# Start of the first layer: order and halving of the opening weight loads, modulation sums, transposes and first products

A Trainium2 kernel in Tile, reviewed for correctness before it was run.

## The reference

~~~python
import jax
import jax.numpy as jnp
from jax import lax
import numpy as np
D_MODEL = 2048
BATCH = 1
SEQ = 512
DEPTH = 2
N_MIXERS = 2
N_RET_LAYERS = (DEPTH + 1) // 2
N_MLA_LAYERS = DEPTH // 2
EPS = 1e-6
ROPE_BASE = 10000.0
BLOCK = 128
RET_HEADS = 8
RET_DK = D_MODEL // RET_HEADS
RET_DV = 2 * RET_DK
RET_WIDTH = RET_HEADS * RET_DV
RET_QK = RET_HEADS * RET_DK
RET_IN = 2 * RET_QK + 2 * RET_WIDTH
MLA_HEADS = 16
MLA_NOPE = 128
MLA_ROPE = 64
MLA_V = 128
MLA_Q_RANK = 512
MLA_KV_RANK = 512
MLA_WIDTH = MLA_HEADS * MLA_V
MLA_IN = MLA_Q_RANK + MLA_KV_RANK + MLA_ROPE + MLA_WIDTH
kernel_name = "hybrid_retention_mla_adaln"
def rmsnorm(x, g):
    xf = x.astype(jnp.float32)
    y = xf * lax.rsqrt(jnp.mean(xf * xf, axis=-1, keepdims=True) + EPS)
    return (y * g.astype(jnp.float32)).astype(x.dtype)
def rope(x, pos):
    d = x.shape[-1]
    inv_freq = ROPE_BASE ** (-jnp.arange(0, d, 2, dtype=jnp.float32) / d)
    ang = pos.astype(jnp.float32)[:, :, None, None] * inv_freq
    cos = jnp.cos(ang).astype(x.dtype)
    sin = jnp.sin(ang).astype(x.dtype)
    x1, x2 = x[..., : d // 2], x[..., d // 2:]
    return jnp.concatenate([x1 * cos - x2 * sin, x2 * cos + x1 * sin], axis=-1)
def chunkwise_retention(q, k, v):
    B, S, H, _ = q.shape
    nc = S // BLOCK
    log_gamma = jnp.log1p(-jnp.exp2(-5.0 - jnp.arange(H, dtype=jnp.float32)))
    idx = jnp.arange(BLOCK, dtype=jnp.float32)
    diff = idx[:, None] - idx[None, :]
    d_intra = jnp.where(diff >= 0, jnp.exp(log_gamma[:, None, None] * jnp.maximum(diff, 0.0)), 0.0)
    xi = jnp.exp(log_gamma[:, None] * (idx + 1.0))[None, :, :, None]
    zeta = jnp.exp(log_gamma[:, None] * (BLOCK - 1.0 - idx))[None, :, :, None]
    chunk_decay = jnp.exp(log_gamma * BLOCK)[None, :, None, None]
    def to_chunks(t):
        return t.astype(jnp.float32).reshape(B, nc, BLOCK, H, t.shape[-1]).transpose(1, 0, 3, 2, 4)
    def step(state, inp):
        qi, ki, vi = inp
        scores = jnp.einsum('bhnd,bhmd->bhnm', qi, ki) * d_intra
        inner = jnp.einsum('bhnm,bhmv->bhnv', scores, vi)
        cross = jnp.einsum('bhnd,bhdv->bhnv', qi, state) * xi
        state = state * chunk_decay + jnp.einsum('bhmd,bhmv->bhdv', ki, vi * zeta)
        return state, inner + cross
    state0 = jnp.zeros((B, H, q.shape[-1], v.shape[-1]), jnp.float32)
    _, out = lax.scan(step, state0, (to_chunks(q), to_chunks(k), to_chunks(v)))
    return out.transpose(1, 0, 3, 2, 4).reshape(B, S, H, v.shape[-1])
def retention_branch(h, pos, w_in, gn_g, w_out):
    B, S, _ = h.shape
    proj = h @ w_in
    q, k, v, g = jnp.split(proj, [RET_QK, 2 * RET_QK, 2 * RET_QK + RET_WIDTH], axis=-1)
    q = rope(q.reshape(B, S, RET_HEADS, RET_DK), pos)
    k = rope(k.reshape(B, S, RET_HEADS, RET_DK), pos) * (RET_DK ** -0.5)
    v = v.reshape(B, S, RET_HEADS, RET_DV)
    y = chunkwise_retention(q, k, v)
    mu = jnp.mean(y, axis=-1, keepdims=True)
    var = jnp.mean(jnp.square(y - mu), axis=-1, keepdims=True)
    y = (y - mu) * lax.rsqrt(var + EPS)
    y = (y.reshape(B, S, RET_WIDTH) * gn_g.astype(jnp.float32)).astype(h.dtype)
    return (jax.nn.silu(g) * y) @ w_out
def causal_block_attention(q, k, v):
    B, S, H, dq = q.shape
    nb = S // BLOCK
    scale = dq ** -0.5
    qb = q.reshape(B, nb, BLOCK, H, dq).transpose(1, 0, 3, 2, 4)
    kt = k.transpose(0, 2, 1, 3)
    vt = v.transpose(0, 2, 1, 3)
    key_pos = jnp.arange(S)
    def one_block(args):
        i, qi = args
        s = jnp.einsum('bhqd,bhkd->bhqk', qi, kt).astype(jnp.float32) * scale
        qpos = i * BLOCK + jnp.arange(BLOCK)
        s = jnp.where(key_pos[None, :] <= qpos[:, None], s, -1e30)
        p = jax.nn.softmax(s, axis=-1).astype(vt.dtype)
        return jnp.einsum('bhqk,bhkd->bhqd', p, vt)
    o = lax.map(one_block, (jnp.arange(nb), qb))
    return o.transpose(1, 0, 3, 2, 4).reshape(B, S, H, v.shape[-1])
def mla_branch(h, pos, w_in, q_norm_g, w_uq, kv_norm_g, w_ukv, w_out):
    B, S, _ = h.shape
    proj = h @ w_in
    cq, ckv, k_rope, g = jnp.split(
        proj, [MLA_Q_RANK, MLA_Q_RANK + MLA_KV_RANK, MLA_Q_RANK + MLA_KV_RANK + MLA_ROPE], axis=-1)
    q = (rmsnorm(cq, q_norm_g) @ w_uq).reshape(B, S, MLA_HEADS, MLA_NOPE + MLA_ROPE)
    q = jnp.concatenate([q[..., :MLA_NOPE], rope(q[..., MLA_NOPE:], pos)], axis=-1)
    kv = (rmsnorm(ckv, kv_norm_g) @ w_ukv).reshape(B, S, MLA_HEADS, MLA_NOPE + MLA_V)
    k_nope, v = kv[..., :MLA_NOPE], kv[..., MLA_NOPE:]
    k_rope = rope(k_rope[:, :, None, :], pos)
    k = jnp.concatenate([k_nope, jnp.broadcast_to(k_rope, (B, S, MLA_HEADS, MLA_ROPE))], axis=-1)
    o = causal_block_attention(q, k, v).reshape(B, S, MLA_WIDTH)
    return (jax.nn.silu(g) * o) @ w_out
def setup_inputs(seed: int = 0) -> dict:
    key = jax.random.key(seed)
    ks = jax.random.split(key, 18)
    def w(k, shape, fan_in, gain=1.0):
        return jax.random.normal(k, shape, jnp.float32) * (gain * fan_in ** -0.5)
    def gain(k, shape):
        return 1.0 + 0.05 * jax.random.normal(k, shape, jnp.float32)
    x = jax.random.normal(ks[0], (BATCH, SEQ, D_MODEL), jnp.float32)
    c = jax.random.normal(ks[1], (BATCH, D_MODEL), jnp.float32)
    start = jax.random.randint(ks[2], (BATCH, 1), 0, 1024, dtype=jnp.int32)
    positions = start + jnp.arange(SEQ, dtype=jnp.int32)[None, :]
    return {
        "x": x,
        "c": c,
        "positions": positions,
        "ada_w": w(ks[3], (DEPTH, D_MODEL, 3 * D_MODEL), D_MODEL, 0.5),
        "ada_b": 0.01 * jax.random.normal(ks[4], (DEPTH, 3 * D_MODEL), jnp.float32),
        "norm_g": gain(ks[5], (DEPTH, D_MODEL)),
        "ret_w_in": w(ks[6], (N_RET_LAYERS, D_MODEL, RET_IN), D_MODEL),
        "ret_gn_g": gain(ks[7], (N_RET_LAYERS, RET_WIDTH)),
        "ret_w_out": w(ks[8], (N_RET_LAYERS, RET_WIDTH, D_MODEL), RET_WIDTH),
        "mla_w_in": w(ks[9], (N_MLA_LAYERS, D_MODEL, MLA_IN), D_MODEL),
        "mla_q_norm_g": gain(ks[10], (N_MLA_LAYERS, MLA_Q_RANK)),
        "mla_w_uq": w(ks[11], (N_MLA_LAYERS, MLA_Q_RANK, MLA_HEADS * (MLA_NOPE + MLA_ROPE)), MLA_Q_RANK),
        "mla_kv_norm_g": gain(ks[12], (N_MLA_LAYERS, MLA_KV_RANK)),
        "mla_w_ukv": w(ks[13], (N_MLA_LAYERS, MLA_KV_RANK, MLA_HEADS * (MLA_NOPE + MLA_V)), MLA_KV_RANK),
        "mla_w_out": w(ks[14], (N_MLA_LAYERS, MLA_WIDTH, D_MODEL), MLA_WIDTH),
        "final_norm_g": gain(ks[15], (D_MODEL,)),
    }
def reference(x, c, positions, ada_w, ada_b, norm_g, ret_w_in, ret_gn_g, ret_w_out,
              mla_w_in, mla_q_norm_g, mla_w_uq, mla_kv_norm_g, mla_w_ukv, mla_w_out,
              final_norm_g):
    c_act = jax.nn.silu(c)
    for i in range(DEPTH):
        mod = (c_act @ ada_w[i] + ada_b[i])[:, None, :]
        shift, scale, gate = jnp.split(mod, 3, axis=-1)
        h = rmsnorm(x, norm_g[i]) * (1.0 + scale) + shift
        j = i // N_MIXERS
        if i % N_MIXERS == 0:
            y = retention_branch(h, positions, ret_w_in[j], ret_gn_g[j], ret_w_out[j])
        else:
            y = mla_branch(h, positions, mla_w_in[j], mla_q_norm_g[j], mla_w_uq[j],
                           mla_kv_norm_g[j], mla_w_ukv[j], mla_w_out[j])
        x = x + gate * y
    return rmsnorm(x, final_norm_g)
_drawn_inputs = setup_inputs
def setup_inputs(seed=0):
    import zlib
    import numpy as np
    out = dict(_drawn_inputs(seed))
    spreads = {}
    factors = {'ada_b': 5.757,
     'norm_g': 2.897,
     'ret_gn_g': 5.685,
     'mla_q_norm_g': 8.0,
     'mla_kv_norm_g': 8.0}
    for name, (base, spread) in spreads.items():
        noise = np.random.default_rng([zlib.crc32(name.encode()), seed]).standard_normal(out[name].shape)
        drawn = base * np.exp(spread * noise) if base else spread * noise
        out[name] = jnp.asarray(drawn.astype(out[name].dtype))
    for name, factor in factors.items():
        out[name] = (out[name] * factor).astype(out[name].dtype)
    return out
~~~

## The kernel before

This version passed the check below.

Parts that the change does not touch are left out, as marked.

~~~python
import math
from contextlib import ExitStack, contextmanager
import concourse.bass as bass
import concourse.tile as tile
from concourse import mybir
from concourse.masks import make_causal_mask, make_identity
from concourse._compat import with_exitstack
F32 = mybir.dt.float32
F32R = mybir.dt.float32r
I32 = mybir.dt.int32
AF = mybir.ActivationFunctionType
ALU = mybir.AluOpType
AX = mybir.AxisListType
P = 128
T = 512
NT = T // P
D = 2048
KD = D // P
EPS = 1e-6
RH = 8
MH = 16
def rope_frequencies(d):
# ... lines 23 to 25 left out
def shape_constants():
# ... lines 27 to 29 left out
    rot[:, 1] = np.tile(rope_frequencies(64), 4)
    rot[:, 2] = np.tile(np.repeat(np.array([-1.0, 1.0], np.float32), 32), 2)
# ... lines 32 to 62 left out
):
    nc = tc.nc
    PE, ACT, DVE, POOL = nc.tensor, nc.scalar, nc.vector, nc.gpsimd
# ... lines 66 to 68 left out
    base = ctx.enter_context(tc.tile_pool(name="base", bufs=1))
    psum = ctx.enter_context(tc.tile_pool(name="psum", bufs=4, space=bass.MemoryType.PSUM))
    dram = ctx.enter_context(tc.tile_pool(name="dram", bufs=1, space=bass.MemoryType.DRAM))
    qk_d = dram.tile([RH * T, T], F32, name="qk_d")
    v_d = dram.tile([RH * T, T], F32, name="v_d")
    g_d = dram.tile([RH * T, T], F32, name="g_d")
    x1_d = dram.tile([D, T], F32, name="x1_d")
    sg2_d = dram.tile([D, T], F32, name="sg2_d")
    o2_d = dram.tile([D, T], F32, name="o2_d")
    c_d = dram.tile([1, D], F32, name="c_d")
    def big(name, dt=F32R):
        return base.tile([P, 2, T], dt, tag="big", bufs=16, name=name)
    def k4(name, dt=F32R):
        return base.tile([P, 2, T], dt, tag="k4", bufs=8, name=name)
    def k4b(name, dt=F32R):
        return base.tile([P, 2, T], dt, tag="k4b", bufs=4, name=name)
    def tmp(name, shape=(P, T)):
        return base.tile(list(shape), F32, tag="tmp", bufs=6, name=name)
    def acc(name):
        return psum.tile([P, T], F32, tag="acc", bufs=4, name=name)
    def aux(name):
        return psum.tile([P, T], F32, tag="aux", bufs=4, name=name)
    def small(name, n=1):
        return base.tile([P, n], F32, tag="small", bufs=24, name=name)
    ident = base.tile([P, P], F32, name="ident")
    make_identity(nc, ident)
    mask = base.tile([P, P], F32, name="mask")
    make_causal_mask(nc, mask, mask_val=-1e30)
    ones = base.tile([P, P], F32, name="ones")
    DVE.memset(ones, 1.0)
    few = base.tile([P, 2 * NT], F32, name="few")
    rt, mhalf = few[:, :NT], few[:, NT:]
    DVE.memset(mhalf, -0.5)
    def rsqrt(src, n, mul, name):
        v = small(f"{name}_v", n)
        DVE.tensor_scalar(out=v, in0=src, scalar1=mul, scalar2=EPS, op0=ALU.mult, op1=ALU.add)
        r = small(f"{name}_r", n)
        POOL.tensor_tensor(out=r, in0=v, in1=mhalf[:, :n], op=ALU.pow)
        return r
    def split(src, hi, lo):
        ACT.copy(hi, src)
        DVE.tensor_sub(lo, src, hi.bitcast(F32))
    def load_w(parts, a, b, name, later=None, where=None, halved=False):
        raw = base.tile([P, a, b], F32, tag="raw", bufs=3, name=f"{name}_raw")
# ... lines 113 to 119 left out
        return hi, lo
    def rows(w, u, n, c0, cn):
        return w[u * n * P : (u + 1) * n * P, c0 : c0 + cn].rearrange("(k p) n -> p k n", p=P)
    def whole(raw):
        return raw
    def mm3(o, lhs, rhs, first, last, seeded=False):
        PE.matmul(o, lhs[0], rhs[0], start=first and not seeded, stop=False, skip_group_check=seeded)
        PE.matmul(o, lhs[0], rhs[1], start=False, stop=False, skip_group_check=seeded)
        return PE.matmul(o, lhs[1], rhs[0], start=False, stop=last, skip_group_check=seeded)
    def chunk(units, banks, lhs, rhs, evac, tail=1, order=None, seeded=False):
        nu, nb = len(units), len(banks)
        order = order or range(nb)
        def emit(w, kts, ki, b, first, last):
            mm3(banks[b], lhs(w, ki, kts[ki], b), rhs(w, ki, kts[ki], b), first, last, seeded)
        for ui, (load, kts) in enumerate(units[: nu - tail]):
# ... lines 135 to 138 left out
            for ki, b in steps:
                emit(w, kts, ki, b, ui == 0 and ki == 0, False)
            yield
        ws = [(load(), kts) for load, kts in units[nu - tail :]]
        for b in range(nb):
            for ti, (w, kts) in enumerate(ws):
                for ki in range(len(kts)):
                    emit(w, kts, ki, b, nu == tail and ti == 0 and ki == 0, ti == tail - 1 and ki == len(kts) - 1)
            evac(b, banks[b])
        yield
    def run(gen, n=None, each=None):
        i = 0
        while n is None or i < n:
            if each is not None:
                each(i)
            if next(gen, StopIteration) is StopIteration:
                return
            i += 1
# ... lines 157 to 164 left out
    vcol = base.tile([P, P + 56], F32, name="vcol")
    POOL.dma_start(vcol, vecs)
    bias_c = (vcol[:, 0:32], vcol[:, 32:64])
    norm_c = (vcol[:, 64:80], vcol[:, 80:96])
    gn_c = vcol[:, 96:128]
# ... lines 170 to 172 left out
    EVEN, ASIDE = 16, 0
    def pair_tile(pool, tag, name):
        return pool.tile([P, 2 * 1024 + EVEN], F32R, tag=tag, bufs=1, name=name)
    a_col, b_col, gate_c, ready, n_pairs = [], [], [], {}, [0]
    for i in range(3):
        ready[i] = pair_tile(base, f"pair{i}", f"pair_{i}")
        if i < 2:
            for cols, name in ((a_col, "a_col"), (b_col, "b_col"), (gate_c, "gate_c")):
                cols.append(base.tile([P, KD], F32, name=f"{name}{i}"))
    def next_pair(name):
        i = n_pairs[0] % 3
        n_pairs[0] += 1
        return ready.pop(i, None) or pair_tile(base, f"pair{i}", name)
    def parts_of(pair, shape, at):
        n = math.prod(shape[1:])
        views = [pair[:, 1024 * i + at : 1024 * i + at + n] for i in range(2)]
        return views if len(shape) == 2 else [v.rearrange("p (k n) -> p k n", k=shape[1]) for v in views]
    def two_tiles(where, shape, name, at=EVEN):
        if where is None:
            return parts_of(next_pair(name), shape, at)
        return [base.tile(list(shape), F32R, tag=t, bufs=n, name=f"{name}_{i}") for i, (t, n) in enumerate(where)]
    def modulate(i, ps_shift, ps_scale, k0, n):
        if ps_shift is not None:
            DVE.tensor_add(b_col[i][:, k0 : k0 + n], ps_shift, bias_c[i][:, k0 : k0 + n])
        if ps_scale is not None:
            s = small(f"mod{i}_{k0}", n)
            DVE.tensor_add(s, ps_scale, bias_c[i][:, KD + k0 : KD + k0 + n])
            return DVE.scalar_tensor_tensor(
                out=a_col[i][:, k0 : k0 + n], in0=s, scalar=1.0,
                in1=norm_c[i][:, k0 : k0 + n], op0=ALU.add, op1=ALU.mult,
            )
    def make_h(i, kt, src, dst):
        sc, bi = a_col[i][:, kt : kt + 1], b_col[i][:, kt : kt + 1]
        ACT.activation(dst[:, 0, :], src, AF.Identity, bias=bi, scale=sc)
        hf = tmp(f"h{i}_{kt}f")
        ACT.activation(hf, src, AF.Identity, bias=bi, scale=sc)
        return lambda: DVE.tensor_sub(dst[:, 1, :], hf, dst[:, 0, :].bitcast(F32))
    def rot(pool, name):
        return pool.tile([P, T], F32, tag="rot", bufs=2, name=name)
    def rotary_tables(cos, sin, col, signed, name, queue):
        pos_i = base.tile([P, T], I32, tag="tmp", bufs=6, name=f"{name}_pi")
# ... lines 214 to 216 left out
        DVE.tensor_copy(r, pos_i)
        DVE.tensor_scalar(out=r, in0=r, scalar1=rt[:, col : col + 1], scalar2=None, op0=ALU.mult)
        magic = 1.5 * 2.0**23
        DVE.tensor_scalar(out=k, in0=r, scalar1=1.0 / (2 * math.pi), scalar2=magic, op0=ALU.mult, op1=ALU.add)
        DVE.tensor_scalar(out=k, in0=k, scalar1=-magic, scalar2=None, op0=ALU.add)
        yield
# ... lines 223 to 227 left out
        for _ in range(4):
# ... lines 229 to 231 left out
            for q in (kh, k):
                DVE.scalar_tensor_tensor(out=r, in0=q, scalar=-part, in1=r, op0=ALU.mult, op1=ALU.add)
            yield
        lim = 3.1415925
        DVE.tensor_scalar(out=r, in0=r, scalar1=lim, scalar2=-lim, op0=ALU.min, op1=ALU.max)
        DVE.scalar_tensor_tensor(out=k, in0=r, scalar=-1.0, in1=r, op0=ALU.mult, op1=ALU.max)
        yield
        ACT.activation(sin, r, AF.Sin)
        ACT.activation(cos, k, AF.Sin, bias=rt[:, 3:4], scale=-1.0)
        if signed:
            DVE.tensor_scalar(out=sin, in0=sin, scalar1=rt[:, 2:3], scalar2=None, op0=ALU.mult)
        yield
    def head_units(w, n_units, c0, cn, name, kn=2):
        return [
            (
                lambda u=u: load_w([(whole, rows(w, u, kn, c0, cn))], kn, cn, f"{name}_{u}"),
                [u * kn + i for i in range(kn)],
            )
            for u in range(n_units)
        ]
    l0 = tc.tile_pool(name="l0", bufs=1)
    l0p = l0.__enter__()
    def qk_parts(h, u):
        return [
            (lambda raw: raw[:, :, 0:256], rows(w_ret_in, u, 2, h * 256, 256)),
            (lambda raw: raw[:, :, 256:512], rows(w_ret_in, u, 2, 2048 + h * 256, 256)),
        ]
    hT = [None] * KD
    crow = ones[:, 0:1]
    NU = KD // 2
    first_sets = {
        "qk": (4, lambda w, kt, b: (w_block(w, kt % 2, b), act_row(hT[kt]))),
        "g": (4, lambda w, kt, b: (w_block(w, kt % 2, b), act_row(hT[kt]))),
        "v": (4, lambda w, kt, b: (act_block(hT[kt], b), w_row(w, kt % 2))),
    }
    banks = {}
    partial = {}
    loaded = {}
    def first_load(kind, u):
        cn = 512
        where = (("k4b", 4), ("k4b", 4)) if kind == "g" else None
        raw = big(f"{kind}0_{u}_raw", F32) if u == 0 else base.tile(
            [P, 2, cn], F32, tag="raw", bufs=3, name=f"{kind}0_{u}_raw"
        )
        c0 = {"v": 4096, "g": 8192}.get(kind)
        for dst, src in qk_parts(0, u) if kind == "qk" else [(whole, rows(w_ret_in, u, 2, c0, cn))]:
            nc.sync.dma_start(dst(raw), src)
        def prepare():
            hl = two_tiles(where, [P, 2, cn], f"{kind}0_{u}_p")
            ACT.copy(hl[0], raw)
            loaded[kind, u] = hl
            return lambda: DVE.tensor_sub(hl[1], raw, hl[0].bitcast(F32))
        return prepare
    def load_mod(kt, s):
        aw = l0p.tile([P, D], F32, tag="aw", bufs=4, name=f"aw_{kt}_{s}")
        n = 2 if kt == 0 else 1
        for j in range(n):
            cols = slice(j * D // n, (j + 1) * D // n)
            nc.sync.dma_start(aw[:, cols], ada_t[0, s * D + kt * P : s * D + (kt + 1) * P, cols])
        return aw
    mods = {}
    mod_halves = {}
    def sum_mod(kt, s, half=None):
        aw, n = mods[kt, s], 1 if half is None else 2
        if half != 1:
            mod_halves[kt, s] = small(f"mc_{kt}_{s}", n)
        col, j = mod_halves[kt, s], half or 0
        cols = slice(j * D // n, (j + 1) * D // n)
        DVE.scalar_tensor_tensor(
            out=aw[:, cols], in0=aw[:, cols], scalar=1.0, in1=c_all[:, cols], op0=ALU.mult, op1=ALU.mult,
            accum_out=col[:, j : j + 1],
        )
        if half == 1:
            both = small(f"mc_{kt}_{s}b")
            DVE.tensor_add(both, col[:, 0:1], col[:, 1:2])
            col = both
        if half != 0:
            mods[kt, s] = col
    def make_first(kt):
        k1 = slice(kt, kt + 1)
        queued(lambda: ACT.activation(b_col[0][:, k1], mods[kt, 0], AF.Identity, bias=bias_c[0][:, k1]))
        queued(
            lambda: ACT.activation(
                a_col[0][:, k1], mods[kt, 1], AF.Identity, bias=bias1[:, k1], scale=norm_c[0][:, k1]
            )
        )
        dst, src = big(f"hT_{kt}"), xT[kt // 2][:, kt % 2, :]
        hT[kt] = dst
        sc, bi = a_col[0][:, k1], b_col[0][:, k1]
        queued(lambda: ACT.activation(dst[:, 0, :], src, AF.Identity, bias=bi, scale=sc))
        hf = tmp(f"h0_{kt}f")
        queued(lambda: ACT.activation(hf, src, AF.Identity, bias=bi, scale=sc))
        return lambda: DVE.tensor_sub(dst[:, 1, :], hf, dst[:, 0, :].bitcast(F32))
    def swap(old, new):
        if old is not None:
            partial[old] = []
            for b, ps in enumerate(banks[old]):
                keep = l0p.tile([P, T], F32, tag="part", bufs=5, name=f"part_{old}_{len(loaded)}_{b}")
                ACT.copy(keep, ps)
                partial[old].append(keep)
        banks[new] = [acc(f"{new}0_{len(loaded)}_{b}") for b in range(4)]
        for b, keep in enumerate(partial.pop(new, ())):
            ACT.copy(banks[new][b], keep)
    def products(kind, kt):
# ... lines 336 to 338 left out
    def product(kind, kt, b, late):
        lhs, rhs = first_sets[kind][1](loaded[kind, kt // 2], kt, b)
        passes = [(0, 0), (0, 1), (1, 0)]
        low = passes.pop(2 if kind == "v" else 1)
        for i, j in (low,) if late else passes:
            PE.matmul(
                banks[kind][b], lhs[i], rhs[j], start=kt == 0 and i + j == 0, stop=kt == KD - 1 and late,
                skip_group_check=True,
            )
# ... lines 348 to 352 left out
    A_, V_, T_, S_ = (getattr(mybir.EngineType, e) for e in ("Activation", "DVE", "PE", "SP"))
    @contextmanager
    def behind(*engines):
        with ExitStack() as stack:
            for e in engines:
                ins = next((i for i in reversed(nc.cur_bb.bb.instructions) if i.engine == e), None)
                if ins is not None:
                    stack.enter_context(tc.issue_after(ins))
            yield
# ... lines 362 to 364 left out
    H = T // 2
    def sums_tile(n, more):
        shape = [P, 2, 2, H]
        if n < 8:
            return base.tile(shape, F32R, tag="k4", bufs=8, name=f"sums_{n}")
        if n < 12:
            return base.tile(shape, F32R, tag="k4b", bufs=4, name=f"sums_{n}")
# ... lines 372 to 388 left out
    def staged0(name):
        f = base.tile([P, 4, H], F32, tag="k4b", bufs=4, name=name)
        return f[:, 0:2, :], f[:, 2:4, :]
    xs = [[big(f"x_{t}_{j}", F32) for j in range(2)] for t in range(NT)]
    for t in range(NT):
        for j in range(2):
            nc.sync.dma_start(
                xs[t][j], x[t * P : (t + 1) * P, j * 1024 : (j + 1) * 1024].rearrange("p (a b) -> p a b", a=2)
            )
    prepares = {}
    def load_first(kind, u):
        prepares[kind, u] = queued(first_load, kind, u)
    def load_mods(kt):
        for s in range(2):
            mods[kt, s] = queued(load_mod, kt, s)
    load_mods(0)
    load_first("v", 0)
    load_first("g", 0)
    load_mods(1)
    load_first("qk", 0)
    c_all = l0p.tile([P, D], F32, name="c_all")
    queued(ACT.dma_start, c_all[0:1, :], c)
    queued(ACT.dma_start, rt, rot_c)
    queued(ACT.activation, small("silu_first"), ones[:, 0:1], AF.Silu)
    c_ps = [acc(f"c_ps{j}") for j in range(4)]
    for j, ps in enumerate(c_ps):
        queued(PE.matmul, ps, ones[0:1, :], c_all[0:1, j * T : (j + 1) * T], True, True)
    def silu(j):
        ACT.activation(c_all[:, j * T : (j + 1) * T], c_ps[j], AF.Silu)
    bias1 = l0p.tile([P, KD], F32, name="bias1")
    ss = [small(f"x_ss_{t}", 2) for t in range(NT)]
    norm = [None] * NT
    def square(t):
        ACT.activation(k4b(f"x_sq_{t}_0", F32), xs[t][0], AF.Square, accum_out=ss[t][:, 0:1])
        DVE.scalar_tensor_tensor(
            out=k4b(f"x_sq_{t}_1", F32), in0=xs[t][1], scalar=1.0, in1=xs[t][1], op0=ALU.mult, op1=ALU.mult,
            accum_out=ss[t][:, 1:2],
        )
        s1 = small(f"x_s1_{t}")
        DVE.tensor_add(s1, ss[t][:, 0:1], ss[t][:, 1:2])
        norm[t] = rsqrt(s1, 1, 1.0 / D, f"x_{t}")
    diags = []
    def diagonal(t):
        diags.append(l0p.tile([P, P], F32, tag="diag", bufs=4, name=f"x_diag{t}"))
        DVE.tensor_scalar(out=diags[t], in0=ident, scalar1=norm[t], scalar2=None, op0=ALU.mult)
    tables_d = dram.tile([4 * P, T], F32, name="tables_d")
    ret_tables = [rot(l0p, f"ret_{n}") for n in ("cos", "sin")]
    tables = rotary_tables(*ret_tables, 0, False, "ret", ACT)
    xT = [k4(f"xT_{u}", F32) for u in range(NU)]
    xT_ps = []
    def transpose(t):
        if t == 0:
            xT_ps.extend(aux(f"xT_ps_{kt}") for kt in range(4))
        for kt in range(4):
            queued(
                PE.matmul, xT_ps[kt][:, t * P : (t + 1) * P],
                xs[t][0][:, kt // 4, (kt % 4) * P : (kt % 4 + 1) * P], diags[t], True, True,
            )
    for t in range(NT):
        queued(square, t)
        queued(silu, t)
        if t == 0:
            queued(
                lambda: DVE.scalar_tensor_tensor(
                    out=bias1, in0=bias_c[0][:, KD:], scalar=1.0, in1=norm_c[0], op0=ALU.add, op1=ALU.mult
                )
            )
        else:
            queued(diagonal, t - 1)
            transpose(t - 1)
    POOL.dma_start(c_d, c_all[0:1, :])
    queued(sum_mod, 0, 0, 0)
    queued(diagonal, NT - 1)
    transpose(NT - 1)
    for kt in range(4):
        queued(ACT.copy, xT[kt // 2][:, kt % 2, :], xT_ps[kt])
    x_r = aux("x_r")
    for t in range(NT):
        queued(PE.matmul, x_r[:, t * P : (t + 1) * P], ones, diags[t], True, True)
    factors = tmp("x_factors")
    more_ps = [aux(f"xT_ps_{kt}") for kt in (4, 5)]
    for t in range(NT):
        for kt, ps in zip((4, 5), more_ps):
            queued(
                PE.matmul, ps[:, t * P : (t + 1) * P], xs[t][0][:, kt // 4, (kt % 4) * P : (kt % 4 + 1) * P], diags[t],
                True, True,
            )
    def normalise(u):
        DVE.tensor_mul(xT[u], xT[u], factors.unsqueeze(1).to_broadcast([P, 2, T]))
    def load_unit(u):
        here, there = ("v", "qk") if u % 2 == 0 else ("qk", "v")
        load_first(here, u)
        load_mods(2 * u)
        if u > 2:
            queued(nc.sync.dma_start, xT[u], x_t[u])
        load_first("g", u)
        mods[2 * u + 1, 0] = queued(load_mod, 2 * u + 1, 0)
        load_first(there, u)
        mods[2 * u + 1, 1] = queued(load_mod, 2 * u + 1, 1)
    late = {}
    sums1 = {}
    def prepare_ahead(u, first=None, between=lambda: None):
        here, there = ("v", "qk") if u % 2 == 0 else ("qk", "v")
        low = queued(prepares[here, u])
        queued(sum_mod, 2 * u, 0)
        if first is not None:
            queued(first)
        if u > 2:
            queued(normalise, u)
        queued(low)
        queued(sum_mod, 2 * u, 1)
        between()
        low = queued(make_first, 2 * u)
        queued(sum_mod, 2 * u + 1, 0)
        queued(low)
        low = queued(prepares["g", u])
        late[u] = queued(prepares[there, u])
        queued(low)
        queued(sum_mod, 2 * u + 1, 1)
    def prepare_behind(u):
        low = queued(make_first, 2 * u + 1)
        queued(late[u])
        return low
    load_unit(1)
    queued(sum_mod, 0, 0, 1)
    low_v = queued(prepares["v", 0])
    for half in range(2):
        queued(sum_mod, 0, 1, half)
    low = make_first(0)
    queued(low_v)
    queued(low)
    queued(ACT.copy, factors, x_r)
    low_g = queued(prepares["g", 0])
    queued(sum_mod, 1, 0)
    queued(low_g)
    for i, ps in enumerate(more_ps):
        queued(ACT.copy, xT[2][:, i, :], ps)
    queued(sum_mod, 1, 1)
    swap(None, "v")
    queued(products, "v", 0)
    banks["g"] = [aux(f"g0_{b}") for b in range(4)]
    queued(products, "g", 0)
    low_qk = queued(prepares["qk", 0])
    low = make_first(1)
    queued(low_qk)
    low_qk = queued(prepares["qk", 1])
    queued(sum_mod, 2, 0, 0)
    queued(low)
    queued(products, "v", 1)
    queued(products, "g", 1)
    queued(swap, "v", "qk")
    queued(sum_mod, 2, 0, 1)
    queued(low_qk)
    queued(sum_mod, 2, 1)
    low = make_first(2)
    queued(sum_mod, 3, 0)
    queued(low)
    low = queued(prepares["g", 1])
    late[1] = queued(prepares["v", 1])
    queued(low)
    queued(sum_mod, 3, 1)
    low = prepare_behind(1)
    queued(bank_products, "qk", 0)
    for u in range(1, NU):
        here, there = ("v", "qk") if u % 2 == 0 else ("qk", "v")
        more = u + 1 < NU
        turns0 = [(kind, kt) for kind in (here, "g") for kt in (2 * u, 2 * u + 1)]
        def turn_over():
            for turn in turns0:
                queued(products, *turn)
            if more:
                queued(swap, here, there)
        if more:
            load_unit(u + 1)
            prepare_ahead(u + 1, low, turn_over)
        else:
            for i in range(7):
                if i == 1:
                    queued(low)
                queued(next, tables)
# ... lines 569 to 572 left out
        else:
            first_raw = base.tile([P, 2, T], F32, tag="raw", bufs=3, name="qk1_0_r")
            with behind(S_):
                for dst, src in qk_parts(1, 0):
                    nc.sync.dma_start(dst(first_raw), src)
            turn_over()
            for b, ps in enumerate(banks["qk"]):
                st = tmp(f"qk0_st{b}")
                queued(ACT.copy, st, ps)
                POOL.dma_start(qk_d[b * P : (b + 1) * P, :], st)
            queued(swap, None, "v")
            first_hl = two_tiles(None, [P, 2, T], "qk1_0_p")
            queued(ACT.copy, first_hl[0], first_raw)
            for _ in tables:
                pass
            for n, t in enumerate(ret_tables):
                POOL.dma_start(tables_d[n * P : (n + 1) * P, :], t)
            sum_parts = [queued(form_sums, 0, hT, sums1, staged0, None, True)]
            queued(DVE.tensor_sub, first_hl[1], first_raw, first_hl[0].bitcast(F32))
            sum_parts.append(queued(form_sums, 1, hT, sums1, staged0, None, True))
            for b, ps in enumerate(banks["g"]):
                st = tmp(f"g0_st{b}")
                queued(ACT.activation, st, ps, AF.Silu)
                POOL.dma_start(g_d[b * P : (b + 1) * P, :], st)
        queued(bank_products, there, u)
    v0 = banks["v"]
    l0.__exit__(None, None, None)
    lp = tc.tile_pool(name="lp", bufs=1)
    lpp = lp.__enter__()
    own_ready = [pair_tile(lpp, "own", "own_pair")]
    def keep_rows(ps, dst_d, r0, name, func=AF.Identity, own=None):
        st = lpp.tile([P, T], F32, tag="st", bufs=2, name=name) if own is None else own(name)
        ACT.activation(st, ps, func)
        POOL.dma_start(dst_d[r0 : r0 + P, :], st)
    def form(acts, sums, n, u, b):
# ... lines 608 to 612 left out
        return tuple(s[:, (n - 1) % 2, a, b * P : (b + 1) * P] for a in range(2))
    wvg = w_ret_in[:, 4096:12288].rearrange("k (j n) -> k j n", j=2)
    class Step:
        def __init__(self, load=None, prepare=None, multiply=None, follow=None, rows=0, sums=None):
            self.units = [(load, prepare)] if load else []
            self.multiply, self.follow = multiply, follow or (lambda: None)
            self.rows, self.sums = rows, sums
            self.beside = {"load": [], "early": [], "form": [], "multiply": []}
    def plain_steps(nu, kn, parts, cn, name, take, n, lhs, rhs, evac, seeded=False, halved=0, **kw):
        banks = {}
        def step(u):
            w = {}
            def load():
                w["raw"] = base.tile([P, kn, cn], F32, tag="raw", bufs=3, name=f"{name}_{u}_r")
                for dst, src in parts(u):
                    nc.sync.dma_start(dst(w["raw"]), src)
            def prepare():
                w["hl"] = two_tiles(None, [P, kn, cn], f"{name}_{u}_p", ASIDE if u < halved else EVEN)
                split(w["raw"], *w["hl"])
            def multiply():
                if u == 0:
# ... lines 634 to 638 left out
                for ki, b in order:
                    last = u == nu - 1 and ki == kn - 1
                    kt = u * kn + ki
                    mm3(banks[b], lhs(w["hl"], ki, kt, b), rhs(w["hl"], ki, kt, b), kt == 0, last, seeded)
            def follow():
                if u == nu - 1:
                    for b in range(n):
                        evac(b, banks[b])
            res = Step(load, prepare, multiply, follow, **{k: v(u) for k, v in kw.items()})
            res.w, res.banks = w, banks
            return res
# ... lines 650 to 652 left out
    def turns(raw_tags, own):
        n = [0, 0]
        def raw_tile(shape, name):
            n[0] += 1
            pool, tag, bufs = raw_tags[n[0] % len(raw_tags)]
            return pool().tile(shape, F32, tag=tag, bufs=bufs, name=f"{name}_r")
# ... lines 659 to 661 left out
        return raw_tile, part_tiles
    def seven_steps(h, block, form, raw_tile, part_tiles, finish, rows):
        at = EVEN
        x_, s_, y_, z_, m1, m4, m5 = ([None] * 2 for _ in range(7))
        def product(banks, n, u, w, first):
            for b in range(2):
                a = form(n, u, b)
                PE.matmul(banks[b], a[0], w[0], start=first, stop=False, skip_group_check=True)
                PE.matmul(banks[b], a[0], w[1], start=False, stop=False, skip_group_check=True)
                PE.matmul(banks[b], a[1], w[0], start=False, stop=True, skip_group_check=True)
# ... lines 672 to 675 left out
        def step(second, u):
            n = f"vg{h}_{int(second)}{u}"
            w = {}
            def load():
                e_shape = [P, T] if second else [P, 2, T]
                if second:
                    w["o"], w["e"] = raw_tile([P, 2, T], f"{n}o"), raw_tile(e_shape, f"{n}e")
                    nc.sync.dma_start(w["o"], block(2 * u + 1, slice(0, 2)))
                    nc.sync.dma_start(w["e"], block(2 * u, 1))
                else:
                    w["e"], w["o"] = raw_tile(e_shape, f"{n}e"), raw_tile([P, 2, T], f"{n}o")
                    nc.sync.dma_start(w["e"], block(2 * u, slice(0, 2)))
                    nc.sync.dma_start(w["o"], block(2 * u + 1, slice(0, 2)))
            def prepare():
                e, o = w["e"], w["o"]
                if not second:
                    eh, el = part_tiles([P, 2, T], f"{n}e", at)
                    DVE.tensor_sub(e[:, 1, :], e[:, 1, :], e[:, 0, :])
# ... lines 694 to 741 left out
        return [step(second, u) for second in (False, True) for u in range(KD // 2)]
    def seven_rows_steps(name, load_half, acts, sums, raw_tile, part_tiles, finish, rows, level=((False, 0),)):
        x_, s_, y_, z_, m1, m4, m5 = ([] for _ in range(7))
        def moving(n, p):
# ... lines 746 to 749 left out
            return tuple(s[:, (n - 1) % 2, a, :] for a in range(2))
        def product(bank, n, u, w, first):
            for i in range(2):
                a = moving(n, 2 * u + i)
# ... lines 754 to 760 left out
        def put_by(ps, n):
            m = tmp(n)
            ACT.copy(m, ps)
            return m
        def parted_halves(hl, n):
            return [tuple(a[:, :, j * H : (j + 1) * H] for a in hl) for j in range(n)]
        def step(second, u):
            n = f"{name}_{int(second)}{u}"
            w = {}
            ats = (EVEN if (second, u) in level else ASIDE, ASIDE)
            def load():
                w["o"] = w["e"] = None
                for key, odd_ in (("o", 1), ("e", 0)) if second else (("e", 0), ("o", 1)):
# ... lines 774 to 776 left out
                    for c, j in enumerate(js):
                        nc.sync.dma_start(v[:, :, c * H : (c + 1) * H], load_half(u, odd_, j))
            def prepare():
                e, o = w["e"], w["o"]
                if not second:
# ... lines 782 to 855 left out
    def staged1(name):
        f = lpp.tile([P, 4, H], F32, tag="own_r", bufs=3, name=name)
        return f[:, 0:2, :], f[:, 2:4, :]
    def more1(shape, name):
        return lpp.tile(shape, F32R, tag="sums", bufs=4, name=name)
# ... lines 861 to 864 left out
    def qk_steps(h):
# ... lines 866 to 868 left out
        def finish(x, s, y, m4, m5):
# ... lines 870 to 875 left out
            for j, ps in enumerate((x, s)):
                st = lpp.tile([P, T], F32, tag="st", bufs=2, name=f"qk{h}_st{j}")
# ... lines 878 to 897 left out
    def later_modulation(pieces, silu_c, pool, buffers):
        n = 0
        for i, sect, part in pieces:
            name = f"mod_{i}_{sect}_{part}"
            mc = base.tile([P, 2, 8], F32, tag="mod_c", bufs=2, name=f"{name}_c")
            for b in range(8):
                for j in range(2):
                    tag, bufs = buffers[n % len(buffers)]
                    n += 1
                    aw = pool.tile([P, 2, T], F32, tag=tag, bufs=bufs, name=f"{name}_{b}{j}")
# ... lines 908 to 927 left out
    def load_c(pool, tag, bufs):
        halves_ = [pool.tile([P, 2, T], F32, tag=tag, bufs=bufs, name=f"c_{tag}{j}") for j in range(2)]
# ... lines 930 to 934 left out
        return halves_
    def token_sums(ps, ss, n0, n):
        for t in range(n0, n0 + n):
            PE.matmul(ps[:, t : t + 1], ss[:, t * P : (t + 1) * P], crow, start=True, stop=True)
# ... lines 939 to 950 left out
    def l1_tile(tag, bufs, name, shape=(P, T), dt=F32):
        return pools["l1"].tile(list(shape), dt, tag=tag, bufs=bufs, name=name)
# ... lines 953 to 964 left out
    def retention(h, own, own2=None):
# ... lines 966 to 1080 left out
        ]
    def place(pieces, block, first):
        for i, piece in enumerate(pieces):
            for kind, fn in piece.items():
# ... lines 1085 to 1138 left out
    def o1_unit(n, r, u, kn, cn, where=None):
        w = []
        def load():
            w.append(base.tile([P, kn, cn], F32, tag="raw", bufs=3, name=f"o1_{n}_{r}_{u}_r"))
            nc.sync.dma_start(w[0], rows(w_ret_out[2 * n * T : 2 * (n + 1) * T], u, kn, r * T, cn))
        def prepare():
            hl = two_tiles(where, [P, kn, cn], f"o1_{n}_{r}_{u}_p", ASIDE if kn == 1 and u > 3 else EVEN)
            split(w[0], *hl)
            w[:] = hl
        return w, (load, prepare)
    def o1_product(n, w, kt, ki, b, r, c0=0, cols=slice(0, T), last=False):
        a = [p[:, kt % 2, cols] for p in o1_in[n, kt // 2]]
        o = o1_banks[n, r, b][:, cols]
# ... lines 1152 to 1237 left out
    def h2_pair(u, half):
        cols = slice(half * H, (half + 1) * H)
        sides = []
        for kt in (2 * u, 2 * u + 1):
# ... lines 1242 to 1250 left out
            sides.append((kt, t, hi, lo))
        def lows():
            for kt, t, hi, lo in sides:
                DVE.scalar_tensor_tensor(
# ... lines 1255 to 1342 left out
    def l2_tile(tag, bufs, name, shape=(P, T), dt=F32):
        return pools["l2"].tile(list(shape), dt, tag=tag, bufs=bufs, name=name)
# ... lines 1345 to 1369 left out
    def kr_load():
        kr["raw"] = base.tile([P, KD, 64], F32, tag="raw", bufs=3, name="kr_raw")
        nc.sync.dma_start(kr["raw"], w_mla_in[:, 1024:1088].rearrange("(k p) n -> p k n", p=P))
    def kr_prepare():
        kr["w"] = [base.tile([P, 8, 2, 64], F32R, tag="k4b", bufs=4, name=f"kr_w{i}") for i in range(2)]
# ... lines 1375 to 1440 left out
    qn_s = base.tile([P, 16], F32, name="qn_s")[:, :NT]
# ... lines 1442 to 1511 left out
    NPR = MH // 2
    heads2, krope = {}, []
    def parted(src, hi, lo):
        ACT.copy(hi, src)
        return lambda: DVE.tensor_sub(lo, src, hi.bitcast(F32))
# ... lines 1517 to 1537 left out
    def unit_load(kind, pr, u):
        cn = 384 if kind == "uq" else 512
        raw = unit_raw[kind, pr, u] = base.tile([P, 2, cn], F32, tag="raw", bufs=3, name=f"{kind}_{pr}_{u}_r")
# ... lines 1541 to 1607 left out
    def part_values(pr, j):
        v = base.tile([P, 2, 2, 256], F32R, tag="big", bufs=16, name=f"v2_{pr}_{j}")
# ... lines 1610 to 1675 left out
    gate_sums = [base.tile([P, 2, 8], F32, tag="mod_c", bufs=2, name=f"gate_sums{i}") for i in range(2)]
# ... lines 1677 to 1798 left out
    for i, step in enumerate(steps):
        if i == n_p:
            lp.__exit__(None, None, None)
            l1 = tc.tile_pool(name="l1", bufs=1)
            pools["l1"] = l1.__enter__()
            l1_tile("gap", 1, "gap", (P, EVEN))
        if i == n_l2:
            l1.__exit__(None, None, None)
            l2 = tc.tile_pool(name="l2", bufs=1)
# ... lines 1808 to 1870 left out
    ss2 = l2p.tile([P, T], F32, tag="o2", bufs=2, name="x2_ss")
# ... lines 1872 to 1891 left out
    o2_split = {}
    def o2_unit(r, u, kn, cn, where=None):
        halved = kn == 1 and u >= KD - 4
        wt = load_w([(whole, rows(w_mla_out, u, kn, r * T, cn))], kn, cn, f"o2_w{r}_{u}", where=where, halved=halved)
# ... lines 1896 to 1898 left out
        return wt, o2_split[k]
    def o2_moving(w, kt, cols=slice(0, T)):
        return tuple(a[:, kt % 2, cols] for a in w[1])
    def o2_out(kt, ps, half=None):
        cols = slice(0, T) if half is None else slice(half * H, (half + 1) * H)
        if kt not in o2_res:
            tag, bufs = ("sg", 3) if kt >= 13 else ("pp", 5)
            o2_res[kt] = l2p.tile([P, T], F32, tag=tag, bufs=bufs, name=f"o2_xr{kt}")
# ... lines 1907 to 1931 left out
    ends = []
    def o2_product(u, w, b, cols=slice(0, T)):
        for i, j in ((0, 0), (0, 1), (1, 0)):
            PE.matmul(
# ... lines 1936 to 1973 left out
    def final(half, j, engine=DVE, factor=None):
        cols = slice(half * H, (half + 1) * H)
        y = base.tile([P, 2, H], F32, tag="big", bufs=16, name=f"y_{half}_{j}")
# ... lines 1977 to 2014 left out
    def scaled(n):
        t, q, ps = turned[n]
        y = base.tile([P, 2, H], F32, tag="big", bufs=16, name=f"y_1_{t}_{q}").rearrange("p a n -> p (a n)")
# ... lines 2018 to 2041 left out
_INS = [
# ... lines 2043 to 2045 left out
def kernel(**inputs):
# ... lines 2047 to 2064 left out
    for name, a in named:
        arrays[name] = a
        args.append(nc.dram_tensor(name, a.shape, _mybir.dt.from_np(a.dtype), kind="ExternalInput").ap())
    args.append(nc.dram_tensor("out_0_dram", (2, KD // 2, P, 2, T // 2), _mybir.dt.float32, kind="ExternalOutput").ap())
# ... lines 2069 to 2075 left out
~~~

## The change

The change shortens the time before the tensor engine can begin the first layer's products. The first v and g weight blocks are loaded and split in two halves, so that the products of k-tile 0 need only half of each block. The modulation sums and the shift column of k-tile 0 move earlier, and one square moves from the vector engine to the scalar engine. Work that k-tile 0 does not need, such as the evacuation of `x_r` and of transposes 4 and 5, is placed after the first products.

~~~diff
--- before.py
+++ after.py
@@ -273,21 +273,31 @@
         raw = big(f"{kind}0_{u}_raw", F32) if u == 0 else base.tile(
             [P, 2, cn], F32, tag="raw", bufs=3, name=f"{kind}0_{u}_raw"
         )
         c0 = {"v": 4096, "g": 8192}.get(kind)
-        for dst, src in qk_parts(0, u) if kind == "qk" else [(whole, rows(w_ret_in, u, 2, c0, cn))]:
-            nc.sync.dma_start(dst(raw), src)
-        def prepare():
-            hl = two_tiles(where, [P, 2, cn], f"{kind}0_{u}_p")
-            ACT.copy(hl[0], raw)
-            loaded[kind, u] = hl
-            return lambda: DVE.tensor_sub(hl[1], raw, hl[0].bitcast(F32))
+        def load(*ki):
+            for dst, src in qk_parts(0, u) if kind == "qk" else [(whole, rows(w_ret_in, u, 2, c0, cn))]:
+                if ki:
+                    nc.sync.dma_start(dst(raw)[:, ki[0]], src[:, ki[0]])
+                else:
+                    nc.sync.dma_start(dst(raw), src)
+        def prepare(*ki):
+            if (kind, u) not in loaded:
+                loaded[kind, u] = two_tiles(where, [P, 2, cn], f"{kind}0_{u}_p")
+            hi, lo, src = (t[:, ki[0]] if ki else t for t in (*loaded[kind, u], raw))
+            ACT.copy(hi, src)
+            return lambda: DVE.tensor_sub(lo, src, hi.bitcast(F32))
+        if kind == "qk" or u > 0:
+            load()
+        prepare.load = load
         return prepare
     def load_mod(kt, s):
         aw = l0p.tile([P, D], F32, tag="aw", bufs=4, name=f"aw_{kt}_{s}")
         n = 2 if kt == 0 else 1
         for j in range(n):
             cols = slice(j * D // n, (j + 1) * D // n)
+            if j == 1 and s == 1:
+                queued(prepares["v", 0].load, 0)
             nc.sync.dma_start(aw[:, cols], ada_t[0, s * D + kt * P : s * D + (kt + 1) * P, cols])
         return aw
     mods = {}
     mod_halves = {}
@@ -306,11 +316,15 @@
             DVE.tensor_add(both, col[:, 0:1], col[:, 1:2])
             col = both
         if half != 0:
             mods[kt, s] = col
+    def make_shift(kt):
+        k1 = slice(kt, kt + 1)
+        ACT.activation(b_col[0][:, k1], mods[kt, 0], AF.Identity, bias=bias_c[0][:, k1])
     def make_first(kt):
         k1 = slice(kt, kt + 1)
-        queued(lambda: ACT.activation(b_col[0][:, k1], mods[kt, 0], AF.Identity, bias=bias_c[0][:, k1]))
+        if kt > 0:
+            queued(make_shift, kt)
         queued(
             lambda: ACT.activation(
                 a_col[0][:, k1], mods[kt, 1], AF.Identity, bias=bias1[:, k1], scale=norm_c[0][:, k1]
             )
@@ -400,12 +414,15 @@
         prepares[kind, u] = queued(first_load, kind, u)
     def load_mods(kt):
         for s in range(2):
             mods[kt, s] = queued(load_mod, kt, s)
+    load_first("v", 0)
     load_mods(0)
-    load_first("v", 0)
     load_first("g", 0)
+    prepares["g", 0].load(0)
     load_mods(1)
+    for kind in "vg":
+        queued(prepares[kind, 0].load, 1)
     load_first("qk", 0)
     c_all = l0p.tile([P, D], F32, name="c_all")
     queued(ACT.dma_start, c_all[0:1, :], c)
     queued(ACT.dma_start, rt, rot_c)
@@ -419,12 +436,17 @@
     ss = [small(f"x_ss_{t}", 2) for t in range(NT)]
     norm = [None] * NT
     def square(t):
         ACT.activation(k4b(f"x_sq_{t}_0", F32), xs[t][0], AF.Square, accum_out=ss[t][:, 0:1])
-        DVE.scalar_tensor_tensor(
-            out=k4b(f"x_sq_{t}_1", F32), in0=xs[t][1], scalar=1.0, in1=xs[t][1], op0=ALU.mult, op1=ALU.mult,
-            accum_out=ss[t][:, 1:2],
-        )
+        sq1 = k4b(f"x_sq_{t}_1", F32)
+        if t == NT - 1:
+            ACT.activation(sq1, xs[t][1], AF.Square, accum_out=ss[t][:, 1:2])
+            queued(sum_mod, 0, 0, 0)
+        else:
+            DVE.scalar_tensor_tensor(
+                out=sq1, in0=xs[t][1], scalar=1.0, in1=xs[t][1], op0=ALU.mult, op1=ALU.mult,
+                accum_out=ss[t][:, 1:2],
+            )
         s1 = small(f"x_s1_{t}")
         DVE.tensor_add(s1, ss[t][:, 0:1], ss[t][:, 1:2])
         norm[t] = rsqrt(s1, 1, 1.0 / D, f"x_{t}")
     diags = []
@@ -444,10 +466,13 @@
                 PE.matmul, xT_ps[kt][:, t * P : (t + 1) * P],
                 xs[t][0][:, kt // 4, (kt % 4) * P : (kt % 4 + 1) * P], diags[t], True, True,
             )
     for t in range(NT):
+        if t == NT - 1:
+            queued(silu, t)
         queued(square, t)
-        queued(silu, t)
+        if t < NT - 1:
+            queued(silu, t)
         if t == 0:
             queued(
                 lambda: DVE.scalar_tensor_tensor(
                     out=bias1, in0=bias_c[0][:, KD:], scalar=1.0, in1=norm_c[0], op0=ALU.add, op1=ALU.mult
@@ -456,13 +481,19 @@
         else:
             queued(diagonal, t - 1)
             transpose(t - 1)
     POOL.dma_start(c_d, c_all[0:1, :])
-    queued(sum_mod, 0, 0, 0)
+    queued(sum_mod, 0, 0, 1)
+    queued(sum_mod, 0, 1, 0)
     queued(diagonal, NT - 1)
     transpose(NT - 1)
-    for kt in range(4):
-        queued(ACT.copy, xT[kt // 2][:, kt % 2, :], xT_ps[kt])
+    def keep_x(kt, ps):
+        queued(ACT.copy, xT[kt // 2][:, kt % 2, :], ps)
+    low_v = queued(prepares["v", 0], 0)
+    queued(make_shift, 0)
+    for kt in range(2):
+        keep_x(kt, xT_ps[kt])
+    low_g = queued(prepares["g", 0], 0)
     x_r = aux("x_r")
     for t in range(NT):
         queued(PE.matmul, x_r[:, t * P : (t + 1) * P], ones, diags[t], True, True)
     factors = tmp("x_factors")
@@ -476,23 +507,31 @@
     def normalise(u):
         DVE.tensor_mul(xT[u], xT[u], factors.unsqueeze(1).to_broadcast([P, 2, T]))
     def load_unit(u):
         here, there = ("v", "qk") if u % 2 == 0 else ("qk", "v")
-        load_first(here, u)
+        if u > 1:
+            load_first(here, u)
         load_mods(2 * u)
+        if u == 1:
+            load_first(here, u)
         if u > 2:
             queued(nc.sync.dma_start, xT[u], x_t[u])
         load_first("g", u)
         mods[2 * u + 1, 0] = queued(load_mod, 2 * u + 1, 0)
-        load_first(there, u)
+        if u > 1:
+            load_first(there, u)
         mods[2 * u + 1, 1] = queued(load_mod, 2 * u + 1, 1)
+        if u == 1:
+            load_first(there, u)
     late = {}
     sums1 = {}
     def prepare_ahead(u, first=None, between=lambda: None):
         here, there = ("v", "qk") if u % 2 == 0 else ("qk", "v")
         low = queued(prepares[here, u])
+        if u == 2:
+            queued(first)
         queued(sum_mod, 2 * u, 0)
-        if first is not None:
+        if first is not None and u > 2:
             queued(first)
         if u > 2:
             queued(normalise, u)
         queued(low)
@@ -509,51 +548,54 @@
         low = queued(make_first, 2 * u + 1)
         queued(late[u])
         return low
     load_unit(1)
-    queued(sum_mod, 0, 0, 1)
-    low_v = queued(prepares["v", 0])
-    for half in range(2):
-        queued(sum_mod, 0, 1, half)
+    queued(sum_mod, 0, 1, 1)
     low = make_first(0)
     queued(low_v)
+    queued(low_g)
+    for kt in range(2, 4):
+        keep_x(kt, xT_ps[kt])
+    queued(sum_mod, 1, 0)
     queued(low)
-    queued(ACT.copy, factors, x_r)
-    low_g = queued(prepares["g", 0])
-    queued(sum_mod, 1, 0)
-    queued(low_g)
-    for i, ps in enumerate(more_ps):
-        queued(ACT.copy, xT[2][:, i, :], ps)
-    queued(sum_mod, 1, 1)
     swap(None, "v")
     queued(products, "v", 0)
     banks["g"] = [aux(f"g0_{b}") for b in range(4)]
     queued(products, "g", 0)
+    queued(sum_mod, 1, 1)
+    lows = [queued(prepares[kind, 0], 1) for kind in "vg"]
+    low = make_first(1)
+    for low_w in lows:
+        queued(low_w)
     low_qk = queued(prepares["qk", 0])
-    low = make_first(1)
+    queued(low)
     queued(low_qk)
-    low_qk = queued(prepares["qk", 1])
     queued(sum_mod, 2, 0, 0)
-    queued(low)
     queued(products, "v", 1)
     queued(products, "g", 1)
     queued(swap, "v", "qk")
+    queued(ACT.copy, factors, x_r)
+    for i, ps in enumerate(more_ps):
+        keep_x(4 + i, ps)
+    low_qk = queued(prepares["qk", 1])
     queued(sum_mod, 2, 0, 1)
+    queued(sum_mod, 2, 1)
     queued(low_qk)
-    queued(sum_mod, 2, 1)
     low = make_first(2)
     queued(sum_mod, 3, 0)
     queued(low)
     low = queued(prepares["g", 1])
+    queued(low)
     late[1] = queued(prepares["v", 1])
-    queued(low)
     queued(sum_mod, 3, 1)
     low = prepare_behind(1)
     queued(bank_products, "qk", 0)
     for u in range(1, NU):
         here, there = ("v", "qk") if u % 2 == 0 else ("qk", "v")
         more = u + 1 < NU
         turns0 = [(kind, kt) for kind in (here, "g") for kt in (2 * u, 2 * u + 1)]
+        if u == 1:
+            turns0 = [(kind, kt) for kt in (2, 3) for kind in (here, "g")]
         def turn_over():
             for turn in turns0:
                 queued(products, *turn)
             if more:
~~~

## The check

The check is the build for the chip, then a run in the instruction-level simulator with its race detector on. The run must end, and the outputs must be finite and agree with the reference within bounds. The ways it can end:

A. it passes
B. a data race: two accesses to the same memory (SBUF, PSUM or DRAM) that nothing orders, a PSUM bank conflict among them
C. a semaphore race: a wait that different increments can meet, or an increment or clear that is not ordered with a wait and can change what the wait sees
D. deadlock or hang: instructions wait on each other for ever, whether the build finds the cycle, the simulator stops, or the run times out
E. NaN or inf turns up in an output or on the way
F. wrong values: finite, but they differ from the reference by more than the check allows
G. a read of memory that was never written or still holds another tile's data, or an access out of bounds
H. the build refuses the kernel: no space, an operand or instruction that the hardware rules do not allow, or a check of the builder such as low-precision accumulation
I. the chip stops the program with an error

## The review, before the run

`queued` itself is left out. Its uses and the `behind` helper show that it runs a function with each traced instruction placed after the latest one on the same engine. Program order is therefore taken as engine order on ACT, DVE, PE and SP.

**Halved loads.** `load(0)` and `load(1)` write `raw[:, 0]` and `raw[:, 1]`. `prepare(0)` and `prepare(1)` read the same halves. The pair is allocated once, guarded by `if (kind, u) not in loaded`. Each returned lambda keeps its own `hi`, `lo` and `src`. Both low parts of half 0 are queued before `queued(products, "v", 0)`, and those of half 1 before `queued(products, "v", 1)`. Safe.

**Modulation.** `silu(3)` now precedes `square(3)`. `sum_mod(0, 0, 0)` reads columns 0 to 1023 of `c_all`, written by silu 0 and 1. `make_shift(0)` follows `sum_mod(0, 0, 1)`, so `mods[0, 0]` is already the finished column. The nested load in `load_mod` fires only for kt 0, s 1, because n is 1 for every other kt and the test also asks for s 1. Safe.

**SBUF slots.** `aw` has 4 buffers, and `aw_2_0` waits only for the sums of `aw_0_0`. `raw` holds qk1, g1 and v1 in 3 buffers. `k4b` holds the two g0 tiles after the squares are finished. `big` has 8 + 3 + 5 tiles before any reuse. No cycle was found here.

**`xT` readers.** `keep_x(0)` precedes `make_first(0)`, `keep_x(1)` precedes `make_first(1)`, and `keep_x(2)` precedes `make_first(2)`. Safe.

**PSUM tag `aux`, 4 buffers.** `acc` takes the other 4. Each tile is 512 fp32, one 2 KiB bank, and the Trainium skill (page "PSUM — Partial Sum Buffer") gives 8 banks per partition, so no spare bank exists. The tiles are first written in this order:
- `xT_ps_0` to `xT_ps_3` take all four slots.
- `x_r` takes a slot after `keep_x(0)`.
- `xT_ps_4` takes one after `keep_x(1)`.
- `xT_ps_5` takes one after `keep_x(2)`. That copy now comes later on ACT, but needs nothing from the blocked matmuls.
- `g0_0` takes the last one after `keep_x(3)`.
- `g0_1`, `g0_2` and `g0_3` need `x_r`, `xT_ps_4` and `xT_ps_5` to be released.

In the old version `queued(ACT.copy, factors, x_r)` and the two `more_ps` copies stood before `queued(products, "g", 0)`. All four slots could then come free. Now those three copies stand after `queued(swap, "v", "qk")`. Following the waits:
1. `products("g", 0)` on PE writes all four g banks, so it needs the three copies done.
2. The copy of `x_r` and both `keep_x(4 + i, ps)` are behind `swap` on ACT.
3. `swap` runs `ACT.copy(keep, ps)` on `banks["v"]`, which needs `products("v", 1)`.
4. `products("v", 1)` is behind `products("g", 0)` on PE.

This is a closed cycle. Three aux tiles are live and four more are wanted, with four slots in all. A tile is released only after all its accessors, so `x_r` cannot be released early. The NoSync edges keep the scheduler from moving the copies forward. The build should report a slot deadlock before any simulation.

The place that deserves the least trust is the new position of the `factors` copy and the `keep_x(4 + i, ps)` loop, relative to `banks["g"]`. One escape is a `queued` that does not order ACT, which its use with `ACT.copy` and `ACT.dma_start` makes unlikely.

**Numerics.** The same sums and products are formed, and one square moves to ACT. No concern.

Chances: A 6%, B 1%, C 1%, D 87%, E 0.5%, F 1%, G 1.5%, H 1.5%, I 0.5%.

Forecast: D

## The result

The version deadlocked.

~~~text
DeadlockException: Deadlock detected!
Tile g0_1_313 (needed by I-318, InstMatmult from kernel.py::358) is waiting for a slot of tag 'aux' of pool 'psum' (bufs=4); all of that tag's slots are held by g0_0_312, xT_ps_4_256, xT_ps_5_257, x_r_250.
Tile v0_2_raw_439 (needed by I-440, InstDMACopy from kernel.py::282) is waiting for a slot of tag 'raw' of pool 'base' (bufs=3); all of that tag's slots are held by g0_1_raw_273, qk0_1_raw_270, v0_1_raw_279.
If the tiles on a line above must be live at the same time, raise bufs= for their tag or give some of them another tag.
  line 2111, in kernel: with _tile.TileContext(nc) as tc:
~~~

## The repair

A later version passed the same check. Against the failing version:

~~~diff
--- before.py
+++ after.py
@@ -549,39 +549,39 @@
         queued(late[u])
         return low
     load_unit(1)
     queued(sum_mod, 0, 1, 1)
     low = make_first(0)
     queued(low_v)
     queued(low_g)
     for kt in range(2, 4):
         keep_x(kt, xT_ps[kt])
+    queued(ACT.copy, factors, x_r)
+    for i, ps in enumerate(more_ps):
+        keep_x(4 + i, ps)
     queued(sum_mod, 1, 0)
     queued(low)
     swap(None, "v")
     queued(products, "v", 0)
     banks["g"] = [aux(f"g0_{b}") for b in range(4)]
     queued(products, "g", 0)
     queued(sum_mod, 1, 1)
     lows = [queued(prepares[kind, 0], 1) for kind in "vg"]
     low = make_first(1)
     for low_w in lows:
         queued(low_w)
     low_qk = queued(prepares["qk", 0])
     queued(low)
     queued(low_qk)
     queued(sum_mod, 2, 0, 0)
     queued(products, "v", 1)
     queued(products, "g", 1)
     queued(swap, "v", "qk")
-    queued(ACT.copy, factors, x_r)
-    for i, ps in enumerate(more_ps):
-        keep_x(4 + i, ps)
     low_qk = queued(prepares["qk", 1])
     queued(sum_mod, 2, 0, 1)
     queued(sum_mod, 2, 1)
     queued(low_qk)
     low = make_first(2)
     queued(sum_mod, 3, 0)
     queued(low)
     low = queued(prepares["g", 1])
     queued(low)
~~~

## Which parts matter

Each of these was run through the same check:

- only the part of the repair at lines 558 to 558 (from `queued(sum_mod, 1, 0)`) of the failing version: deadlocked, as before
- only the part of the repair at lines 576 to 578 (from `queued(ACT.copy, factors, x_r)`) of the failing version: was refused by the build ("  line 2108, in kernel: with _tile.TileContext(nc) as tc:")

## Why

**The cause.** The change moved `queued(ACT.copy, factors, x_r)` and the `more_ps` copies, now `keep_x(4 + i, ps)`, from before `queued(products, "g", 0)` to after `queued(swap, "v", "qk")`. Those copies are the only readers shown of `x_r`, `xT_ps_4` and `xT_ps_5`. A tile gives up its slot only after all its accessors, so the three tiles now stay live past the first g products.

**Code order.**
1. The matmuls that write `x_r`, then those that write `xT_ps_4` and `xT_ps_5`. These tiles are the holders.
2. `keep_x` for k-tiles 2 and 3, the last readers of `xT_ps_2` and `xT_ps_3`.
3. `queued(products, "v", 0)`, then `queued(products, "g", 0)`, which first writes `g0_0` to `g0_3`. The waiter is here.
4. `queued(products, "v", 1)` and `queued(products, "g", 1)`.
5. `queued(swap, "v", "qk")`, whose `ACT.copy(keep, ps)` reads the v banks.
6. The copies of `x_r`, `xT_ps_4` and `xT_ps_5`, the last readers of the holders.

**The arithmetic.** `aux` has `bufs=4`. Three slots go to `x_r`, `xT_ps_4` and `xT_ps_5`, and the fourth to `g0_0`. The matmul that needs `g0_1` finds none. These are the waiter and the four holders of the message's first line.

**The cycle.** The g products at step 3 wait for the copies at step 6. On ACT those copies stand behind the swap at step 5. The swap needs the v products at step 4, which stand on PE behind step 3. The body of `queued` is left out. The deadlock fits the reading that it keeps each engine in code order, since nothing else shown would hold the three copies back.

**The `raw` line is a consequence.** `v0_2_raw` is first written by `load_unit(2)` and waits for one of the slots held by `qk0_1_raw`, `g0_1_raw` and `v0_1_raw`. `queued(prepares["qk", 1])`, which reads `qk0_1_raw`, comes after the swap and the copies. The prepares of `g` and `v` for unit 1 come later still. The passing version keeps `prepares["qk", 1]` after the swap and keeps three `raw` buffers, so that placement alone does no harm.

**The repair.** It moves the three copies to just after `keep_x` for k-tiles 2 and 3, ahead of both first products. They then need only matmuls already issued, and three aux slots come free without any g or v product. This removes the cycle and does not merely quiet the check.

Both halves of the move are needed. With only the early copies added, the late ones remain accessors of the same tiles, and the version still deadlocked. With only the late copies removed, the build refused the kernel. The text given for that names no cause; `factors` and the `xT[2]` contents losing their only visible writers would be consistent with it, but that is not settled.

The halved loads, the moved square, `make_shift` and the new `sum_mod` order all stay in the passing version, so they do not cause the deadlock by themselves. Raising `bufs` for `aux`, as the message suggests, has no room: `acc` and `aux` already take four PSUM banks each, and the Trainium skill's PSUM page gives eight per partition. Whether the repair costs time before the first products is not shown.

## On a chip

The build stops, so no program reaches a chip. If the same order were emitted with its waits, PE and ACT would wait on each other for ever, since the Trainium skill's PSUM page gives ScalarE a strict FIFO queue and says that matmuls start and complete in program order. Without the slot wait, a g product would overwrite a bank such as `x_r` before it was copied; this rests on that page and the code, and was not run.

## The review in hindsight

The review was right, and the message names the tiles it counted. The deciding step was listing the `aux` tiles in order of first write and asking who releases each: "`g0_1`, `g0_2` and `g0_3` need `x_r`, `xT_ps_4` and `xT_ps_5` to be released". It then followed those releases through ACT to `swap` and back through PE to the g products.

It also stated its main assumption, that `queued` keeps program order on each engine, and named a `queued` that does not order ACT as one thing that would make the forecast fail.

One small gap is the SBUF paragraph. It counts "`raw` holds qk1, g1 and v1 in 3 buffers" and finds no cycle, but does not say that the next `raw` tile, `v0_2_raw`, would stall too, because `prepares["qk", 1]` now follows the swap. That stall follows from the aux cycle and does not alter the forecast.

## What to carry to other kernels

When a change moves the copy that empties a PSUM tile, list the tiles of that tag in order of first write, and check that each later tile's slot is freed by something that does not itself wait for that tile's first writer. If engines are held in code order, follow the moved copy back along its own queue: it must not stand behind work that needs the blocked matmuls. An early copy does not free the slot while a later reader of the same tile remains. When a deadlock message lists two tags, look for the one whose wait explains the other.
